# A change to a kernel

A Trainium2 kernel in Tile. Each change is traced through the code before it is run; then its result is given, and at the end why.

## The inputs

From the reference program:

~~~python
D_MODEL = 1024
BATCH = 1
SEQ = 512
DEPTH = 1
CHUNK = 64
QBLK = 128
N_MIXERS = 4
N_MEM = 256
ATT_HEADS = 16
ATT_HD = D_MODEL // ATT_HEADS
ML_HEADS = 4
ML_DK = D_MODEL // 2 // ML_HEADS
ML_DV = D_MODEL // ML_HEADS
GLA_HEADS = 4
GLA_DK = D_MODEL // 2 // GLA_HEADS
GLA_DV = D_MODEL // GLA_HEADS
GLA_RANK = 16
GLA_TAU = 16.0
XA_HEADS = 4
XA_HD = D_MODEL // XA_HEADS
D_FF = 2816
CONV_W = 3
DN_ALPHA = (2.0 * DEPTH) ** 0.25
DN_BETA = (8.0 * DEPTH) ** -0.25
LN_EPS = 1e-5
RMS_EPS = 1e-6
FOX_F_BIAS = 2.0
ML_F_BIAS = 3.0
SB_IN = 3 * D_MODEL
FOX_IN = 3 * D_MODEL + ATT_HEADS
ML_WIDTHS = [ML_HEADS * ML_DK, ML_HEADS * ML_DK, ML_HEADS * ML_DV, ML_HEADS * ML_DV, ML_HEADS, ML_HEADS]
GLA_WIDTHS = [GLA_HEADS * GLA_DK, GLA_HEADS * GLA_DK, GLA_HEADS * GLA_DV, GLA_HEADS * GLA_DV, GLA_RANK]
F32 = jnp.float32
HEAD_A = 64
N_HEADS_A = 8
C_A = N_HEADS_A * HEAD_A
R_DECAY = 64
R_ICLR = 64
R_VRES = 32
GN_EPS = HEAD_A * 1e-5
C_B = 512
C_C = 512
N_POOL_GROUPS = 4
def setup_inputs(seed=0):
    out = dict(first_inputs(seed))
    for name, value in second_inputs(seed + 1).items():
        if name != "x":
            out[name + "_2"] = value
    return out
def setup_inputs(seed=0):
    import zlib
    import numpy as np
    out = dict(_drawn_inputs(seed))
    spreads = {}
    factors = {'ffn_conv_b': 4.148,
     'rwkv_w_up_2': 28.766,
     'rwkv_a0_2': 4.333,
     'rwkv_k_k_2': 13.595,
     'rwkv_gn_b_2': 7.606,
     'rwkv_k_a_2': 2.693}
    for name, (base, spread) in spreads.items():
        noise = np.random.default_rng([zlib.crc32(name.encode()), seed]).standard_normal(out[name].shape)
        drawn = base * np.exp(spread * noise) if base else spread * noise
        out[name] = __import__('jax').numpy.asarray(drawn.astype(out[name].dtype))
    for name, factor in factors.items():
        out[name] = (out[name] * factor).astype(out[name].dtype)
    return out
~~~

## The kernel

This version passes the check below. Parts that the changes do not touch are left out, as marked.

~~~python
import math
from contextlib import ExitStack
import concourse.bass as bass
import concourse.tile as tile
from concourse import mybir
from concourse._compat import with_exitstack
from concourse.masks import make_identity
F32 = mybir.dt.float32
F32R = mybir.dt.float32r
I32 = mybir.dt.int32
AF = mybir.ActivationFunctionType
ALU = mybir.AluOpType
PSUM = bass.MemoryType.PSUM
P = 128
S = 512
D = 1024
KC = D // P
NT = S // P
M = 256
HD = 64
NPAIR = 8
FF = 2816
NF = FF // P
ALPHA = 2.0 ** 0.25
LN_EPS = 1e-5
RMS_EPS = 1e-6
MAGIC = 0x5F3759DF
COLS = {}
_at = 0
for _n, _w in (("ffw0", 2 * NF), ("ffw1", 2 * NF), ("ffw2", 2 * NF), ("ffb", 2 * NF), ("mu", 17), ("w0", 4), ("a0", 4),
               ("k_k", 4), ("k_a", 4), ("r_k", 4), ("gn_w", 4), ("gn_b", 4), ("cw0", 4), ("cw1", 4), ("cw2", 4),
# ... lines 32 to 34 left out
C0 = float(math.exp(-0.5))
GN_EPS = 64e-5
def f32(ap):
    return ap.bitcast(F32)
class Split:
    def __init__(self, hi, lo):
        self.hi, self.lo = hi, lo
@with_exitstack
def model_kernel(ctx: ExitStack, tc: tile.TileContext, a: dict, out: bass.AP, dbg: dict):
    nc = tc.nc
    stop = dbg.get("stop")
    V, G, A, T = nc.vector, nc.gpsimd, nc.scalar, nc.tensor
    ctx.enter_context(tc.manual_schedule())
    const = ctx.enter_context(tc.tile_pool(name="const", bufs=1))
    wp = ctx.enter_context(tc.tile_pool(name="wp", bufs=1))
    big = ctx.enter_context(tc.tile_pool(name="big", bufs=1))
    sm = ctx.enter_context(tc.tile_pool(name="sm", bufs=1))
    psp = ctx.enter_context(tc.tile_pool(name="psp", bufs=1, space=PSUM))
    ALLS = slice(None)
    tok = lambda t: slice(t * P, (t + 1) * P)
    rows = lambda c: slice(32 * c, 32 * c + 32)
    hrow = lambda e: slice(HD * e, HD * e + HD)
    c3 = lambda x: x.rearrange("p (c t) -> p c t", t=32)
    def bank(tag, name, shape=None):
        return psp.tile(shape or [P, S], F32, tag=tag, bufs={"g": 3, "a": 2, "b": 2, "c": 1}[tag], name=name)
    def bigt(name, shape, dt=F32R):
        return big.tile(shape, dt, tag="B", bufs=5, name=name)
    def big_split(name, shape):
        return Split(bigt(name + "h", shape), bigt(name + "l", shape))
# ... lines 64 to 72 stand in the diff
            return False
        raws[i] = wp.tile([P, 1024], F32, tag="wr", bufs=RAW, name="wr")
        nc.sync.dma_start(raws[i], units[i])
        loaded[0] += 1
# ... lines 77 to 89 stand in the diff
    def w_take():
        i = taken[0]
        taken[0] += 1
        while i not in ready:
            w_load()
            if not w_conv():
                assert i in ready, "no room for the weights"
        return ready.pop(i)
    def w_done(n=1):
# ... lines 99 to 105 stand in the diff
        return Split(w.hi.rearrange("p (k n) -> p k n", k=k, n=n), w.lo.rearrange("p (k n) -> p k n", k=k, n=n))
    back = []
    clock = [0]
    QUANT = dbg.get("quant", 1700)
    def tick():
        pump()
        for b in list(back):
            if b[1] > 0:
                b[1] -= 1
                continue
            try:
                b[1] = (next(b[0]) or 1) - 1
            except StopIteration:
# ... lines 119 to 124 stand in the diff
    def mm(ps, l, r, start, stop):
        T.matmul(ps, l, r, start=start, stop=stop)
        clock[0] += max(r.shape[-1], 256) / 2.4
        if clock[0] >= QUANT:
            clock[0] = 0
            return True
        return False
    def mm3(ps, pairs, start=True, stop=True, ticks=True):
        n = len(pairs)
        for z in range(3):
            for j, (l, r) in enumerate(pairs):
                due = mm(ps, (l.hi, l.hi, l.lo)[z], (r.hi, r.lo, r.hi)[z], start=start and z == 0 and j == 0,
                         stop=stop and z == 2 and j == n - 1)
                if due and ticks:
                    tick()
    def split_from(ps, hi, lo):
        A.copy(hi, ps)
        V.tensor_tensor(lo, ps, f32(hi), ALU.subtract)
    def split_to(x, hi, lo):
        A.copy(hi, x)
        G.tensor_tensor(lo, x, f32(hi), ALU.subtract)
        return Split(hi, lo)
    def gemm_T(ps, w, x, t0=0, t1=S):
        wv = view(w, KC, P)
        mm3(ps, [(sub(wv, ALLS, k), sub(x, ALLS, k, slice(t0, t1))) for k in range(KC)])
    def chunk(x, n=S, tag="g"):
        ps = bank(tag, "ps_chunk")
        gemm_T(ps[:, 0:n], w_take(), x, 0, n)
        w_done()
        return ps
    def chunks_by_halves(tags, x, between):
        pss = [bank(t, "ps_lead") for t in tags]
        ws = [w_take() for _ in tags]
        for h in range(2):
            for c, (ps, w) in enumerate(zip(pss, ws)):
                gemm_T(ps[:, h * 256:(h + 1) * 256], w, x, h * 256, (h + 1) * 256)
                if h == 0:
                    between(c)
                else:
                    w_done()
# ... lines 165 to 183 stand in the diff
        return colp[:, o:o + n]
    def row_param(make, src, name):
        t = make(name, [P, D])
# ... lines 187 to 204 stand in the diff
    merge_units = lambda n: [u for d in range(0, 8, 2)
                             for u in (a["w_in"][41 + 8 * n + d], a["w_br"][n, d // 2], a["w_in"][42 + 8 * n + d])]
    units += merge_units(1)
    units += [a["w_in"][4 * n + p] for p in (2, 3) for n in range(3)]
    units += [a["w_in"][c + i] for i in range(4) for c in (33, 37)]
# ... lines 210 to 216 stand in the diff
    at_ctx = ExitStack()
    at = at_ctx.enter_context(tc.tile_pool(name="at", bufs=1))
    def att(tag, bufs, name, shape=None, dt=F32):
        return at.tile(shape or [P, S], dt, tag=tag, bufs=bufs, name=name)
    def load_x(k):
        x_raw[k] = att("w", 5, "xr")
        nc.scalar.dma_start(x_raw[k], a["xT"][k])
    def conv_x(k):
# ... lines 225 to 230 stand in the diff
    w_load()
    w_load()
    conv_x(0)
    w_conv()
    for k in range(1, KC):
        if k + 3 < KC:
            load_x(k + 3)
        conv_x(k)
        if k == 3:
            w_conv()
    colp = const.tile([P, a["cols"].shape[1]], F32, name="colp")
    nc.scalar.dma_start(colp, a["cols"])
    ident = const.tile([P, P], F32, name="ident")
    make_identity(nc, ident)
    masks = at.tile([P, 3, S], F32, name="masks")
    G.memset(masks, 0.0)
    for m, o in [(0, 0), (0, 384), (1, 384), (2, 128), (2, 384)]:
        G.affine_select(out=masks[:, m, o:o + P], in_=masks[:, m, o:o + P], pattern=[[-1, P]],
                        compare_op=ALU.is_gt, fill=1.0, base=0, channel_multiplier=1)
    def gemm_qk():
        ps = chunk(xT)
        r = Split(att("qk", 8, "qkh", dt=F32R), att("qk", 8, "qkl", dt=F32R))
        split_from(ps, r.hi, r.lo)
        return r
    vws = []
    def gemm_v(vs, t):
        if not vws:
            vws.extend(view(w_take(), 4, 256) for _ in range(2))
        ps = bank("g", "ps_v", [P, 2, 2, HD])
        mm3(ps.rearrange("p a b d -> p (a b d)"),
            [(sub(xT, ALLS, k, tok(t)), sub(vws[k // 4], ALLS, k % 4)) for k in range(KC)])
        if t == NT - 1:
            vws.clear()
            w_done(2)
        v = att("v", 8, "v", [P, 2, 4, HD], F32R)
        A.copy(v[:, :, 0::3, :], ps)
        V.tensor_tensor(v[:, :, 1:3, :], ps, f32(v[:, :, 0::3, :]), ALU.subtract)
        vs.append(v)
    def attention(hp, q, k, vs):
        w, wT = {}, {}
        def scores(ps, e, i, o):
            n = (i + 1) * P
            mm3(ps[:, o:o + n], [(sub(q, hrow(e), tok(i)), sub(k, hrow(e), slice(0, n)))], ticks=False)
        def weights_of(pss, m):
            keep = att("keep", 2, "keep")
            n = S // len(pss)
            for j, ps in enumerate(pss):
                A.activation(keep[:, j * n:(j + 1) * n], ps[:, 0:n], AF.Sigmoid, scale=-0.125)
# ... lines 279 to 281 left out
            G.tensor_tensor(t[:, 0:S - 1], r[:, 1:S], r[:, 0:S - 1], ALU.subtract)
            zero = {0: t[:, 127:512:384], 1: t[:, 511:512], 2: t[:, 255:512:256]}[m]
            G.memset(zero, 0.0)
            return t
        def group(parts):
            ps = bank("b", "ps_t", [P, 4, P])
            s = Split(att("wth", 5, "wth", dt=F32R), att("wtl", 5, "wtl", dt=F32R))
            for n, (e, i, j) in enumerate(parts):
                src, o = w[e, i]
                T.transpose(ps[:, n], src[:, o + j * P:o + (j + 1) * P], ident)
                wT.setdefault((e, j), (s, n))
            split_from(ps.rearrange("p a b -> p (a b)"), s.hi, s.lo)
        pss = [bank("a", "ps_s") for _ in range(2)]
        for e in range(2):
            scores(pss[e], e, 1, 0)
        t = weights_of(pss, 2)
        w[0, 1], w[1, 1] = (t, 0), (t, 256)
        yield
        for e in range(2):
            ps = bank("a", "ps_s")
# ... lines 302 to 305 left out
            yield
            ps = bank("a", "ps_s")
            scores(ps, e, 3, 0)
            w[e, 3] = (weights_of([ps], 1), 0)
            yield
        def values(e):
            ps = bank("c", "ps_o")
            for j in range(4):
                s, n = wT[e, j]
                wid = (4 - j) * P
                lhs = vs[j][:, hp % 2, 2 * e:2 * e + 2, :].rearrange("p a d -> p (a d)")
                for z, part in enumerate((s.hi, s.lo)):
                    T.matmul(ps[:, j * P:S], lhs, part[:, n * P:n * P + wid],
                             start=(j == 0 and z == 0), stop=(j == 3 and z == 1))
            own, oth = hrow(e), hrow(1 - e)
            A.copy(tmp[own], ps[oth])
            V.tensor_tensor(y[own], ps[own], tmp[own], ALU.add)
        group([(0, i, 0) for i in range(4)])
        group([(0, 1, 1), (0, 2, 1), (0, 3, 1), (0, 3, 3)])
        yield
        group([(0, 2, 2), (0, 3, 2), (1, 2, 2), (1, 3, 2)])
        yield
        group([(1, i, 0) for i in range(4)])
        group([(1, 1, 1), (1, 2, 1), (1, 3, 1), (1, 3, 3)])
        y, tmp = att("y", 1, "y"), att("yt", 1, "yt")
        yield
        values(0)
        yield
        values(1)
        split_to(y, yT.hi[:, hp], yT.lo[:, hp])
    vs = {0: [], 1: [], 2: [], 3: []}
    for hp in range(NPAIR):
        if hp and hp % 2 == 0:
            for t in (2, 3):
                gemm_v(vs[hp // 2], t)
        q = gemm_qk()
        k = gemm_qk()
        if hp == 0:
            for t in range(NT):
                gemm_v(vs[0], t)
        elif hp % 2 and hp < 7:
            for t in (0, 1):
# ... lines 348 to 353 stand in the diff
        nc.scalar.dma_start(m_raw[i], a["memT"][2 * i:2 * i + 2].rearrange("k p m -> p k m"))
    memT = bigt("memT", [P, 2, KC, M])
    memT = Split(memT[:, 0], memT[:, 1])
    for i in range(4):
        A.copy(memT.hi[:, 2 * i:2 * i + 2], m_raw[i])
        V.tensor_tensor(memT.lo[:, 2 * i:2 * i + 2], m_raw[i], f32(memT.hi[:, 2 * i:2 * i + 2]), ALU.subtract)
    kT = bigt("kT", [P, 2, KC, M])
    kT = Split(kT[:, 0], kT[:, 1])
    for c in range(KC):
        ps = chunk(memT, M)
        split_from(ps[:, 0:M], kT.hi[:, c], kT.lo[:, c])
    drain()
    def dump(tiles):
        for k, t in enumerate(tiles):
            nc.sync.dma_start(out[k], t)
    if stop == "y1":
        for k in range(NPAIR):
            t = att("keep", 2, "dbg")
            V.tensor_tensor(t, f32(yT.hi[:, k]), f32(yT.lo[:, k]), ALU.add)
# ... lines 373 to 376 left out
    hres = bigt("hres", [P, NT, D], F32)
    for t in range(NT):
        nc.scalar.dma_start(hres[:, t], a["x"][t])
    stats = {}
    def half(t, n):
        return hres[:, t, n * 512:(n + 1) * 512]
    def row_stats(t, n):
        if n == 0:
            stats[t] = sm.tile([P, 2, 6], F32, tag="bn", bufs=4, name="bn")
        V.bn_stats(stats[t][:, n], half(t, n))
    def add_residual(ps, t, n, scale=ALPHA):
        if scale is None:
            V.tensor_tensor(half(t, n), half(t, n), ps, ALU.add)
        else:
            V.scalar_tensor_tensor(half(t, n), half(t, n), scale, ps, ALU.mult, ALU.add)
    def moments(t):
        mv = sm.tile([P, 2], F32, tag="mv", bufs=4, name="mv")
        V.bn_aggr(mv, stats[t])
        return mv
    def layer_norm(pool, t, g, b):
        mv = moments(t)
        rs = rsqrt(mv[:, 1:2], LN_EPS)
# ... lines 399 to 454 stand in the diff
        pss = [bank("g", "ps_v2") for _ in range(2)]
        for k in range(KC):
            for m in range(2):
# ... lines 458 to 465 stand in the diff
    if stop == "h1":
        dump([hres[:, t] for t in range(NT)])
        xa_ctx.close()
        return
    qT = big_split("qT", [P, KC, S])
    oT = {}
    def memory_head(h):
        pT = Split(four("pTh", [P, 2, S], F32R), four("pTl", [P, 2, S], F32R))
        prs = []
        for t0 in (0, 2):
            ps = bank("a", "ps_z", [P, 2, M])
            for u in range(2):
                mm3(ps[:, u], [(sub(qT, ALLS, 2 * h + c, tok(t0 + u)), sub(kT, ALLS, 2 * h + c)) for c in range(2)],
                    ticks=False)
            mx, nm, sums, ri = (sm.tile([P, 2], F32, tag=n, bufs=4, name=n) for n in ("mx", "nm", "sums", "ri"))
            V.reduce_max(mx, ps, mybir.AxisListType.X)
            V.tensor_scalar(nm, mx, -1.0 / 16, None, ALU.mult)
            e = xa.tile([P, 2, M], F32, tag="e", bufs=2, name="e")
            for u in range(2):
                A.activation(e[:, u], ps[:, u], AF.Exp, scale=1.0 / 16, bias=nm[:, u:u + 1], accum_out=sums[:, u:u + 1])
            V.reciprocal(ri, sums)
            for u in range(2):
                G.tensor_scalar(e[:, u], e[:, u], ri[:, u:u + 1], None, ALU.mult)
            prs.append(e)
            yield
        for t0, pr in zip((0, 2), prs):
            ps = bank("b", "ps_pT", [P, 2, 2, P])
            for u in range(2):
                for m in range(2):
                    T.transpose(ps[:, m, u], pr[:, u, m * P:(m + 1) * P], ident)
            d = (ALLS, ALLS, slice(t0 * P, (t0 + 2) * P))
            split_from(ps.rearrange("p m u t -> p m (u t)"), pT.hi[d], pT.lo[d])
            yield
        for c in range(2):
            ps = bank("c", "ps_o2")
            o = h * 256 + c * P
            mm3(ps, [(sub(vm, ALLS, m, slice(o, o + P)), sub(pT, ALLS, m)) for m in range(2)], ticks=False)
# ... lines 503 to 511 stand in the diff
        if c % 2:
# ... lines 513 to 530 stand in the diff
        return
# ... lines 532 to 538 stand in the diff
        cw = lambda r: col(f"ffw{r}", j)
        c = ff.tile([P, S], F32, tag="c", bufs=3, name="c")
        A.activation(c, ps, AF.Identity, scale=cw(2), bias=col("ffb", j))
        for r in (1, 0):
            V.scalar_tensor_tensor(c[:, 2 - r:S], ps[:, 0:S - 2 + r], cw(r), c[:, 2 - r:S], ALU.mult, ALU.add)
        return c
# ... lines 545 to 559 stand in the diff
            for isv in range(2):
                ps = lead.pop(0) if lead else chunk(hT)
                cs.append(conv(f + NF * isv, ps))
# ... lines 563 to 594 stand in the diff
                for f in range(f0, f1):
                    if (f - f0) % 2 == 0:
                        w = view(w_take(), 2, 512)
                    for t in range(NT):
                        mm3(pss[t], [(sub(gv[f], ALLS, tok(t)), sub(w, ALLS, (f - f0) % 2))], start=f == f0, stop=f == f1 - 1)
                    if (f - f0) % 2:
                        w_done()
                for t in range(NT):
                    finish_down(t, n, pss[t])
    if stop == "x2":
# ... lines 605 to 613 stand in the diff
    def temp(name, shape=None, dt=F32):
# ... lines 615 to 657 stand in the diff
        ps = proj_in()
        s = make(name)
        A.activation(s, ps, AF.Identity, scale=om[:, j:j + 1])
        V.scalar_tensor_tensor(s[:, 1:S], ps[:, 0:S - 1], col("mu", j), s[:, 1:S], ALU.mult, ALU.add)
        return s
    def silu(x, name, ps=False):
        sg = temp(name + "_s")
        A.activation(sg, x, AF.Sigmoid)
        (V if ps else G).tensor_tensor(sg, x, sg, ALU.mult)
        return sg
    NB2 = 2
    misc = bigt("misc", [P, 16, 2, P], F32)
    ar = misc[:, 0:8].rearrange("p (q z h) e d -> p q z (h e d)", q=2, z=2)
    u = misc[:, 8:12]
    st = [misc[:, 12 + z] for z in range(2)]
    dk = misc[:, 14]
    wa = b2.tile([P, S], F32, name="wa")
    pc = b2.tile([P, NB2, 16, 1], F32, name="pc")
    rkv, bvs, keep = {}, {}, {}
    def rwkv_pair(p, ab):
        r, k, v = rkv.pop(p)
        q = p % NB2
        sg, ai = slot("sg"), slot("ai")
        for z, (o, b) in enumerate(((sg, "w0"), (ai, "a0"))):
            ps = bank("b", "ps_wa")
            T.matmul(ps, wup[hrow(z), tok(p)], wa[hrow(z)], start=True, stop=True)
            A.activation(o, ps, AF.Sigmoid, bias=col(b, p))
        sq = slot("sq")
        A.activation(sq, k, AF.Square, scale=col("k_k", p))
        cs = slot("cs")
        V.tensor_tensor_scan(cs, reset.rearrange("p c t -> p (c t)"), sg, 0.0, ALU.mult, ALU.add)
        yield 2
        ps = bank("b", "ps_ss")
        for t in range(NT):
            T.matmul(ps[:, 2 * t:2 * t + 2], sq[:, tok(t)], bd1[:, :, 0], start=True, stop=True)
        ss = sm.tile([P, 8], F32, tag="ss", bufs=2, name="ss")
        V.tensor_scalar(ss, ps[:, 0:8], 1e-24, None, ALU.max)
        ri = rsqrt(ss, 0.0)
        rb = slot("rb", [P, 8, HD])
        A.copy(rb, ri.unsqueeze(2).to_broadcast([P, 8, HD]))
        km = slot("km")
        A.activation(km, ai, AF.Identity, scale=col("k_a", p), bias=oka[:, p:p + 1])
        G.tensor_tensor(km, k, km, ALU.mult)
        dec = b2.tile([P, 16, 33], F32, tag="dec", bufs=1, name="dec")
        G.memset(dec[:, :, 0:1], 1.0)
        A.activation(dec[:, :, 1:33], c3(cs), AF.Exp, scale=-C0)
        inv = slot("inv")
        A.activation(inv, cs, AF.Exp, scale=C0)
        yield 2
        ps = bank("b", "ps_ri")
        for t in range(NT):
            T.transpose(ps[:, tok(t)], rb[:, 2 * t:2 * t + 2].rearrange("p a b -> p (a b)"), ident)
        kk = slot("kk")
        V.scalar_tensor_tensor(kk, k, col("k_k", p), ps, ALU.mult, ALU.mult)
        rk = slot("rk")
        V.scalar_tensor_tensor(rk, r, col("r_k", p), km, ALU.mult, ALU.mult)
        G.tensor_copy(pc[:, q], dec[:, :, 32:33])
        V.tensor_tensor(c3(ar[:, q, 0]), c3(kk), dec[:, :, 0:32], ALU.mult)
        G.tensor_tensor(c3(ar[:, q, 1]), c3(r), dec[:, :, 1:33], ALU.mult)
        yield 2
        ps = bank("b", "ps_rk")
        T.matmul(ps, bd1.rearrange("p a b -> p (a b)"), rk, start=True, stop=True)
# ... lines 720 to 725 left out
        G.tensor_tensor(kt, km, inv, ALU.mult)
        last = pc[:, q].to_broadcast([P, 16, 32])
# ... lines 728 to 762 left out
    def rwkv_steps(b):
# ... lines 764 to 796 left out
        def chunk_solve(p, n):
            src = keep[p][0][0] if n == 0 else avs.pop(p)
# ... lines 799 to 839 left out
        for g in range(16):
# ... lines 841 to 868 left out
            mv = sm.tile([P, 4, 2], F32, tag="gmv", bufs=2, name="gmv")
# ... lines 870 to 899 left out
        ps = proj_in()
        cu = temp("cu")
        A.copy(cu, ps)
        ps = proj_in()
        V.tensor_tensor(cu, ps, cu, ALU.mult)
        y = temp("cy")
        A.activation(y, cu, AF.Identity, scale=col("cw2", i))
        for r in (1, 0):
            V.scalar_tensor_tensor(y[:, 2 - r:S], cu[:, 0:S - 2 + r], col(f"cw{r}", i), y[:, 2 - r:S], ALU.mult, ALU.add)
        ps = proj_in()
# ... lines 910 to 915 left out
        ps = proj_in()
# ... lines 917 to 930 left out
        ps = bank("g", "ps_mix")
# ... lines 932 to 934 left out
    def merge(n):
# ... lines 936 to 939 left out
        for d in range(KC):
# ... lines 941 to 947 left out
            mm3(ps, [(sub(wv, ALLS, d % 2, k), y[k]) for k in range(4)])
            if d % 2:
                w_done()
            if n == 1:
                V.tensor_tensor(merged[:, d], ps, g, ALU.mult)
            else:
                V.tensor_tensor(g, ps, g, ALU.mult)
                G.tensor_tensor(merged[:, d], merged[:, d], g, ALU.add)
# ... lines 956 to 959 left out
    ps = proj_in()
    A.activation(wa, ps, AF.Identity, scale=om[:, 16:17])
    V.scalar_tensor_tensor(wa[:, 1:S], ps[:, 0:S - 1], col("mu", 16), wa[:, 1:S], ALU.mult, ALU.add)
    A.activation(wa[0:64], wa[0:64], AF.Tanh)
    def rwkv_in(b):
        drain()
        beside(rwkv_steps(b))
# ... lines 967 to 976 left out
    pw = quad("pw", [P, 2, 4, P], F32R)
# ... lines 978 to 982 left out
    drain()
    for p in range(4):
        rwkv_out(p)
    if stop == "ya":
        for p in range(4):
            t = slot("dbg")
            V.tensor_tensor(t, f32(ya[p].hi), f32(ya[p].lo), ALU.add)
            nc.sync.dma_start(out[p], t)
        return
    mg = {}
    def fin(d):
        if not mg:
            mg["s"] = big_split("mg", [P, KC, S])
        A.copy(mg["s"].hi[:, d], mT["t"][:, d])
        G.tensor_tensor(mg["s"].lo[:, d], mT["t"][:, d], f32(mg["s"].hi[:, d]), ALU.subtract)
    post = quad("post", [P, D])
    nc.scalar.dma_start(post, a["post_w"][0].partition_broadcast(P))
    merge(0)
    xr = bigt("xr", [P, NT, D], F32)
    for t in range(NT):
        nc.scalar.dma_start(xr[:, t], x2[t])
    oh = [slot(f"oh{t}") for t in range(NT)]
    def finish_out(t, n, ps):
        if n == 0:
            stats[t] = sm.tile([P, 2, 6], F32, tag="bn", bufs=4, name="bn")
            A.copy(oh[t], ps)
        V.bn_stats(stats[t][:, n], ps)
        if n == 0:
            return
        mv = moments(t)
        ms = sm.tile([P, 1], F32, tag="ms", bufs=4, name="ms")
        V.scalar_tensor_tensor(ms, mv[:, 0:1], mv[:, 0:1], mv[:, 1:2], ALU.mult, ALU.add)
        rs = rsqrt(ms, RMS_EPS)
        for z, src in ((0, oh[t]), (1, ps)):
            cs = slice(512 * z, 512 * z + 512)
            f = temp("fin")
# ... lines 1019 to 1025 stand in the diff
    r = {}
    def cols(w):
        k, n = w.shape
        return w.reshape(k // P, P, n // P, P).transpose(2, 1, 0, 3).reshape(n // P, P, k)
    def rows(w, n, kc):
        k, m = w.shape
        return w.reshape(k // (P * kc), kc, P, m // n, n).transpose(3, 0, 2, 1, 4).reshape(m // n, k // (P * kc), P, kc * n)
    def tok(x):
        return x.T.reshape(x.shape[1] // P, P, x.shape[0])
    x, mem = i["x"][0], i["mem"][0]
    r["xT"] = tok(x)
    r["x"] = x.reshape(NT, P, D)
    r["memT"] = tok(mem)
    sb = i["sb_win"][0]
    r["w_qk"] = cols(sb[:, :2 * D])
    r["w_v"] = rows(sb[:, 2 * D:], 256, 4)
    r["w_o"] = rows(i["mix_wo"][0], 512, 2)
    r["w_xk"] = cols(i["xa_wkv"][0][:, :D])
    r["w_xv"] = rows(i["xa_wkv"][0][:, D:], 512, 2)
    r["w_xq"] = cols(i["xa_wq"][0])
    r["w_xo"] = rows(i["xa_wo"][0], 512, 2)
    r["w_up"] = cols(i["ffn_up"][0])
    r["w_dn"] = rows(i["ffn_down"][0], 512, 2)
# ... lines 1049 to 1054 left out
    r["cols"] = np.concatenate([v.reshape(-1, P).T for v in vecs] + [inv], axis=1)
# ... lines 1056 to 1058 left out
    r["w_out"] = rows(s("w_out"), 512, 2)
    r["w_up"], r["w_ff"] = s("rwkv_w_up"), r["w_up"]
    r["a_up"] = s("rwkv_a_up")
    r["pool_w"] = s("pool_w")
    r["pre_w"], r["post_w"] = i["pre_norm_w_2"], i["post_norm_w_2"]
    r["ln_g"] = i["ln_g"][0]
    r["ln_b"] = i["ln_b"][0]
    return {k: np.ascontiguousarray(v) for k, v in r.items()}
def build(nc, arrays, out_shape, dbg):
    args = {n: nc.dram_tensor(f"in_{n}_dram", v.shape, mybir.dt.from_np(v.dtype), kind="ExternalInput").ap()
# ... lines 1069 to 1072 left out
def kernel(**inputs):
    import concourse.bacc as _bacc
    from concourse.bass_utils import run_bass_kernel_spmd as _run
    nc = _bacc.Bacc("TRN2", target_bir_lowering=False, num_devices=1)
    arrays = pack(inputs)
    build(nc, arrays, (1, S, D), {})
    r = _run(nc, [{f"in_{n}_dram": v for n, v in arrays.items()}], core_ids=[0])
    return r.results[0]["out_0_dram"]
~~~

## The check

Each version is built for the chip and then run in the instruction-level simulator with its race detector on. The run must end, and the outputs must be finite and agree with the reference within bounds. A version can fail by a data race, a semaphore race, a deadlock, NaN or inf, wrong values, a read of memory that it has not written, or a refusal by the build. The simulator fills memory that was never written with NaN and refuses most reads of bytes that still belong to an earlier tile. Tile gives a tile its slot at its first write; tiles of one tag take their slots in the order in which the code first writes them, while other ready work may be reordered; a deadlock over slots is found when the kernel is built.

## Change 1, to the kernel above

~~~diff
--- before.py
+++ after.py
@@ -64,9 +64,11 @@
     def sub(s, *idx):
         return Split(s.hi[idx], s.lo[idx])
     units = []
-    loaded, conved, taken, freed = [0], [0], [0], [0]
-    raws, ready = {}, {}
+    spare_units = set()
+    loaded, conved, taken, ringed, freed = [0], [0], [0], [0], [0]
+    raws, ready, spare = {}, {}, []
     RAW, CONV = 2, 4
+    ahead, lo_of = [2], [V]
     def w_load():
         i = loaded[0]
         if i >= len(units) or i >= conved[0] + RAW:
@@ -77,13 +79,21 @@
         return True
     def w_conv():
         i = conved[0]
-        if i >= loaded[0] or i >= freed[0] + CONV:
+        if i >= loaded[0]:
             return False
+        if i in spare_units:
+            if not spare:
+                return False
+            w = spare.pop(0)
+        elif ringed[0] >= freed[0] + CONV:
+            return False
+        else:
+            w = Split(wp.tile([P, 1024], F32R, tag="wh", bufs=CONV, name="wh"),
+                      wp.tile([P, 1024], F32R, tag="wl", bufs=CONV, name="wl"))
+            ringed[0] += 1
         raw = raws.pop(i)
-        w = Split(wp.tile([P, 1024], F32R, tag="wh", bufs=CONV, name="wh"),
-                  wp.tile([P, 1024], F32R, tag="wl", bufs=CONV, name="wl"))
         A.copy(w.hi, raw)
-        V.tensor_tensor(w.lo, raw, f32(w.hi), ALU.subtract)
+        lo_of[0].tensor_tensor(w.lo, raw, f32(w.hi), ALU.subtract)
         ready[i] = w
         conved[0] += 1
         return True
@@ -99,7 +109,7 @@
         freed[0] += n
     def pump():
         w_load()
-        if conved[0] < taken[0] + 2:
+        if conved[0] < taken[0] + ahead[0]:
             w_conv()
         w_load()
     def view(w, k, n):
@@ -119,6 +129,9 @@
                 back.remove(b)
     def drain():
         while back:
+            tick()
+    def until(done):
+        while not done():
             tick()
     def beside(gen, wait=0):
         back.append([gen, wait])
@@ -165,19 +178,18 @@
         return pss
     def rsqrt(v, eps):
         n = v.shape[1]
-        new = lambda name, dt=F32: sm.tile([P, n], dt, tag=f"rs{n}", bufs=8, name=name)
-        ve, yi, y, t = new("rs_v"), new("rs_i", I32), new("rs_y"), new("rs_t")
+        new = lambda name: sm.tile([P, n], F32, tag=f"rs{n}", bufs=12, name=name)
+        ve, nv, y, t = new("rs_v"), new("rs_n"), new("rs_y"), new("rs_t")
         V.tensor_scalar(ve, v, eps, None, ALU.add)
-        V.tensor_scalar(yi, ve.bitcast(I32), 1, None, ALU.logical_shift_right)
-        V.tensor_scalar(y.bitcast(I32), yi, -1, MAGIC, ALU.mult, ALU.add)
+        V.tensor_scalar(nv, v, eps, -0.5, ALU.add, ALU.mult)
+        V.tensor_scalar(y.bitcast(I32), ve.bitcast(I32), -0.5, float(MAGIC), ALU.mult, ALU.add)
         for _ in range(3):
             if n == 1:
-                V.scalar_tensor_tensor(t, y, ve, y, ALU.mult, ALU.mult)
+                V.scalar_tensor_tensor(t, y, nv, y, ALU.mult, ALU.mult)
             else:
                 V.tensor_tensor(t, y, y, ALU.mult)
-                V.tensor_tensor(t, t, ve, ALU.mult)
-            V.tensor_scalar(t, t, -0.5, 1.5, ALU.mult, ALU.add)
-            V.tensor_tensor(y, y, t, ALU.mult)
+                V.tensor_tensor(t, t, nv, ALU.mult)
+            V.scalar_tensor_tensor(y, t, 1.5, y, ALU.add, ALU.mult)
         return y
     def col(name, j=0, n=1):
         o = COLS[name] + j
@@ -187,18 +199,27 @@
         nc.scalar.dma_start(t, src.partition_broadcast(P))
         return t
     parts = [(0, 14), (14, 22)]
+    def rows_units(name, *steps):
+        for n, cs in steps:
+            for c in cs:
+                if n:
+                    spare_units.add(len(units))
+                units.append(a[name][n, c])
     for hp in range(NPAIR):
         qk = [a["w_qk"][hp], a["w_qk"][NPAIR + hp]]
         v = lambda g: [a["w_v"][g, 0], a["w_v"][g, 1]]
         units += qk + v(0) if hp == 0 else qk + v((hp + 1) // 2) if hp % 2 and hp < 7 else qk
     units += [a["w_xk"][c] for c in range(8)]
-    units += [a["w_o"][n, c] for n in range(2) for c in range(4)]
+    rows_units("w_o", (0, range(4)), (1, range(4)))
     units += [a["w_xv"][n, c] for n in range(2) for c in range(4)]
     units += [a["w_xq"][c] for c in range(8)]
-    units += [a["w_xo"][n, c] for n in range(2) for c in range(4)]
+    rows_units("w_xo", (0, range(3)), (1, range(3)), (0, [3]), (1, [3]))
     for f0, f1 in parts:
         units += [a["w_ff"][j] for c in range(f0, f1) for j in (c, NF + c)]
-        units += [a["w_dn"][n, c] for n in range(2) for c in range(f0 // 2, f1 // 2)]
+        if f1 == NF:
+            rows_units("w_dn", *[(n, range(f0 // 2, f1 // 2)) for n in range(2)])
+        else:
+            units += [a["w_dn"][n, c] for n in range(2) for c in range(f0 // 2, f1 // 2)]
     units += [a["w_in"][16]]
     units += [a["w_in"][4 * n + p] for p in (0, 1) for n in range(3)]
     units += [a["w_in"][c + i] for i in range(4) for c in (21, 25, 17, 29)]
@@ -210,7 +231,7 @@
     units += merge_units(2)
     units += [a["w_in"][12 + p] for p in range(4)]
     units += merge_units(0)
-    units += [a["w_out"][n, c] for n in range(2) for c in range(4)]
+    rows_units("w_out", (0, range(4)), (1, range(4)))
     xT = big_split("xT", [P, KC, S])
     yT = big_split("yT", [P, NPAIR, S])
     x_raw = {}
@@ -225,6 +246,25 @@
         xr = x_raw.pop(k)
         A.copy(xT.hi[:, k], xr)
         V.tensor_tensor(xT.lo[:, k], xr, f32(xT.hi[:, k]), ALU.subtract)
+    om = const.tile([P, 17], F32, name="om")
+    oka = const.tile([P, 4], F32, name="oka")
+    bd1 = const.tile([P, 2, HD], F32, name="bd1")
+    tri = const.tile([P, 2, 32], F32, name="tri")
+    wup = const.tile([P, 512], F32, name="wup")
+    def small_constants():
+        V.tensor_scalar(om, col("mu", 0, 17), -1.0, 1.0, ALU.mult, ALU.add)
+        V.tensor_scalar(oka, col("k_a", 0, 4), -1.0, 1.0, ALU.mult, ALU.add)
+        nc.scalar.dma_start(wup[0:64], a["w_up"])
+        nc.scalar.dma_start(wup[64:128], a["a_up"])
+        G.memset(bd1, 0.0)
+        for e in range(2):
+            G.memset(bd1[hrow(e), e], 1.0)
+        G.memset(tri, 1.0)
+        for c in range(4):
+            for z in range(2):
+                v = tri[rows(c), z]
+                G.affine_select(out=v, in_=v, pattern=[[1, 32]], compare_op=ALU.is_gt if z == 0 else ALU.is_ge,
+                                fill=0.0, base=0, channel_multiplier=-1)
     w_load()
     for k in range(4):
         load_x(k)
@@ -348,6 +388,7 @@
                 gemm_v(vs[(hp + 1) // 2], t)
         drain()
         beside(attention(hp, q, k, vs[hp // 2]))
+    small_constants()
     m_raw = []
     for i in range(4):
         m_raw.append(att("qk", 8, "mr", [P, 2, M]))
@@ -399,56 +440,70 @@
         tmp = pool.tile([P, D], F32, tag="lnt", bufs=1, name="lnt")
         V.scalar_tensor_tensor(tmp, hres[:, t], mv[:, 0:1], g, ALU.subtract, ALU.mult)
         V.scalar_tensor_tensor(hres[:, t], tmp, rs, b, ALU.mult, ALU.add)
-    def to_T(src, hT, t):
+    def to_T(src, hT, t, c, diag=None):
+        ps = bank("b", "ps_hT", [P, 4, P])
+        for k in range(4):
+            s = src[:, (4 * c + k) * P:(4 * c + k + 1) * P]
+            if diag is None:
+                T.transpose(ps[:, k], s, ident)
+            else:
+                T.matmul(ps[:, k], s, diag, start=True, stop=True)
+        d = (ALLS, slice(4 * c, 4 * c + 4), tok(t))
+        split_from(ps, hT.hi[d], hT.lo[d])
+    PLAN = [((0, 1), 0, 0, 8), ((0,), 1, 0, 8), ((1,), 1, 0, 8)] + [((t,), n, 0, 8) for t in (2, 3) for n in range(2)]
+    def gemm_rows(x, finish, room, plan=PLAN):
+        spare.extend(room)
+        ahead[0], lo_of[0] = 4, G
+        ws = {}
+        pss = {}
+        for step in plan:
+            if callable(step):
+                step()
+                continue
+            ts, n, k0, k1 = step
+            for k in range(k0, k1):
+                if (n, k // 2) not in ws:
+                    ws[n, k // 2] = view(w_take(), 2, 512)
+                for t in ts:
+                    if k == 0:
+                        pss[t, n] = bank("g", "ps_rows")
+                    mm3(pss[t, n], [(sub(x(k), ALLS, tok(t)), sub(ws[n, k // 2], ALLS, k % 2))], start=k == 0, stop=k == 7)
+                if k % 2 and n == 0 and ts[-1] == 3:
+                    w_done()
+            if k1 == 8:
+                for t in ts:
+                    finish(t, n, pss.pop((t, n)))
+        ahead[0], lo_of[0] = 2, V
+    def spare_in(h, l):
+        h, l = (x.rearrange("p a b -> p (a b)").rearrange("p (u n) -> p u n", n=1024) for x in (h, l))
+        return [Split(h[:, i], l[:, i]) for i in range(4)]
+    turned = set()
+    def turn(src, hT, t, diag=None):
         for c in range(2):
-            ps = bank("b", "ps_hT", [P, 4, P])
-            for k in range(4):
-                T.transpose(ps[:, k], src[:, (4 * c + k) * P:(4 * c + k + 1) * P], ident)
-            d = (ALLS, slice(4 * c, 4 * c + 4), tok(t))
-            split_from(ps, hT.hi[d], hT.lo[d])
-    def gemm_rows(x, finish, early=None, late=None, tags0="ggaa", n_units=4, k0=0, acc=False):
-        nk = 2 * n_units
-        lhs = lambda k, t: sub(x(k), ALLS, tok(t))
-        ws = [view(w_take(), 2, 512) for _ in range(n_units)]
-        pss = {}
-        order = [(t0, k) for t0 in (0, 2) for k in range(nk)]
-        if early is not None:
-            order = [(t0, k) for t0 in (0, 2) for k in range(early)] + [(t0, k) for t0 in (0, 2) for k in range(early, nk)]
-        for t0, k in order:
-            for t in (t0, t0 + 1):
-                if k == 0:
-                    pss[t] = bank(tags0[t], "ps_rows")
-                mm3(pss[t], [(lhs(k, t), sub(ws[k // 2], ALLS, k % 2))], start=k == 0, stop=k == nk - 1)
-            if t0 == 2 and k % 2:
-                w_done()
-            if k == nk - 1:
-                for t in (t0, t0 + 1):
-                    finish(t, 0, pss[t])
-        ws = [view(w_take(), 2, 512) for _ in range(n_units)]
-        for t in range(NT):
-            ps = bank("g", "ps_rows")
-            for k in range(nk):
-                mm3(ps, [(lhs(k, t), sub(ws[k // 2], ALLS, k % 2))], start=k == 0, stop=k == nk - 1)
-                if t == NT - 1 and k % 2:
-                    w_done()
-            finish(t, 1, ps)
-            if late is not None and t:
-                late(t - 1)
+            to_T(src, hT(), t, c, diag)
+            if c == 0:
+                yield
+        turned.add(t)
     xa_ctx = ExitStack()
     xa = xa_ctx.enter_context(tc.tile_pool(name="xa", bufs=1))
     def four(name, shape, dt=F32):
         return xa.tile(shape, dt, tag="four", bufs=2, name=name)
     ln_g, ln_b = row_param(four, a["ln_g"][0], "ln_g"), row_param(four, a["ln_b"][0], "ln_b")
-    hT = Split(*[xa.tile([P, KC, S], F32R, tag="hT", bufs=2, name=f"h1T{z}") for z in range(2)])
-    def finish_norm(pool, ln_g, ln_b):
+    xa_big = lambda name: xa.tile([P, KC, S], F32R, tag="hT", bufs=2, name=name)
+    hT = Split(xa_big("h1Th"), xa_big("h1Tl"))
+    def finish_norm(pool, gb, hT):
         def finish(t, n, ps):
             add_residual(ps, t, n)
             row_stats(t, n)
             if n == 1:
-                layer_norm(pool, t, ln_g, ln_b)
+                layer_norm(pool, t, *gb)
+                beside(turn(hres[:, t], hT, t), 4)
         return finish
-    gemm_rows(lambda k: sub(yT, ALLS, k), finish_norm(xa, ln_g, ln_b), late=lambda t: to_T(hres[:, t], hT, t))
-    vm = xa.tile([P, 2, 2, D], F32R, name="vm")
+    def eight(name, shape):
+        return xa.tile(shape, F32R, tag="eight", bufs=2, name=name)
+    gemm_rows(lambda k: sub(yT, ALLS, k), finish_norm(xa, (ln_g, ln_b), lambda: hT),
+              spare_in(eight("wxh", [P, 8, 512]), eight("wxl", [P, 8, 512])))
+    vm = eight("vm", [P, 2, 2, D])
     vm = Split(vm[:, 0], vm[:, 1])
     for n in range(2):
         ws = [view(w_take(), 2, 512) for _ in range(4)]
@@ -458,8 +513,6 @@
                 mm3(pss[m], [(sub(memT, ALLS, k, tok(m)), sub(ws[k // 2], ALLS, k % 2))], start=k == 0, stop=k == KC - 1)
             if k % 2:
                 w_done()
-            if n == 0 and k == 5:
-                to_T(hres[:, 3], hT, 3)
         for m in range(2):
             d = (ALLS, m, slice(n * 512, (n + 1) * 512))
             split_from(pss[m], vm.hi[d], vm.lo[d])
@@ -503,9 +556,11 @@
             split_from(ps, oT[2 * h + c].hi, oT[2 * h + c].lo)
             if c == 0:
                 yield
-    for i, t in enumerate((bigt("oT0", [P, 4, 2, S]), xa.tile([P, 4, 2, S], F32R, name="oT1"))):
+    for i, t in enumerate((bigt("oT0", [P, 4, 2, S]), eight("oT1", [P, 4, 2, S]))):
         for c in range(4):
             oT[4 * i + c] = Split(t[:, c, 0], t[:, c, 1])
+    until(lambda: len(turned) == NT)
+    turned.clear()
     for c in range(KC):
         ps = chunk(hT)
         split_from(ps, qT.hi[:, c], qT.lo[:, c])
@@ -513,18 +568,19 @@
             if c > 1:
                 drain()
             beside(memory_head(c // 2))
+    gb = []
+    def after_heads():
+        drain()
+        gb.extend(row_param(four, a[n][1], n) for n in ("ln_g", "ln_b"))
+    room = spare_in(xa_big("wxh"), xa_big("wxl"))
     h2 = {}
-    def late2(t):
-        if "s" not in h2:
-            h2["s"] = big_split("h2T", [P, KC, S])
-        to_T(hres[:, t], h2["s"], t)
-    ln = {}
-    def finish2(t, n, ps):
-        if not ln:
-            ln["gb"] = row_param(four, a["ln_g"][1], "ln_g"), row_param(four, a["ln_b"][1], "ln_b")
-        finish_norm(xa, *ln["gb"])(t, n, ps)
-    gemm_rows(lambda k: oT[k], finish2, early=6, late=late2)
-    hT = h2["s"]
+    def h2T():
+        if not h2:
+            h2["t"] = big_split("h2T", [P, KC, S])
+        return h2["t"]
+    gemm_rows(lambda k: oT[k], finish_norm(xa, gb, h2T), room,
+              [((0, 1), 0, 0, 6), ((0,), 1, 0, 6), after_heads, ((0, 1), 0, 6, 8), ((0,), 1, 6, 8)] + PLAN[2:])
+    hT = h2T()
     if stop == "h2":
         dump([hres[:, t] for t in range(NT)])
         xa_ctx.close()
@@ -532,7 +588,16 @@
     xa_ctx.close()
     ff_ctx = ExitStack()
     ff = ff_ctx.enter_context(tc.tile_pool(name="ff", bufs=1))
-    ln_g, ln_b = (row_param(lambda n, s: ff.tile(s, F32, name=n), a[n][2], n) for n in ("ln_g", "ln_b"))
+    ff_row = lambda n, s: ff.tile(s, F32, name=n)
+    ln_g, ln_b = (row_param(ff_row, a[n][2], n) for n in ("ln_g", "ln_b"))
+    pre = row_param(ff_row, a["pre_w"][0], "pre")
+    dram = ctx.enter_context(tc.tile_pool(name="dram", bufs=1, space=bass.MemoryType.DRAM))
+    x2 = dram.tile([NT, P, D], F32, name="x2")
+    h3 = {}
+    def h3T():
+        if not h3:
+            h3["t"] = big_split("h3T", [P, KC, S])
+        return h3["t"]
     gv = {}
     gv_big = {}
     def conv(j, ps):
@@ -545,15 +610,19 @@
     def gated(f, cg, cv):
         A.activation(cg, cg, AF.Gelu_apprx_tanh)
         G.tensor_tensor(cv, cg, cv, ALU.mult)
-        i = f - (0 if f < 14 else 14)
-        if i < 8:
-            if i % 4 == 0:
-                gv_big[i // 4] = bigt("gvb", [P, 4, 2, S])
-            g = gv_big[i // 4][:, i % 4]
+        if f < 8:
+            if f % 4 == 0:
+                gv_big[f // 4] = bigt("gvb", [P, 4, 2, S])
+            g = gv_big[f // 4][:, f % 4]
         else:
-            g = ff.tile([P, 2, S], F32R, tag="gv", bufs=6, name="gv")
+            g = ff.tile([P, 2, S], F32R, tag="gv", bufs=8, name="gv")
         gv[f] = split_to(cv, g[:, 0], g[:, 1])
-    lead = chunks_by_halves("ggga", hT, lambda c: late2(3) if c == 1 else None)
+    def halves_ready(c):
+        if c == 3:
+            until(lambda: len(turned) == NT)
+    until(lambda: {0, 1} <= turned)
+    lead = chunks_by_halves("ggga", hT, halves_ready)
+    turned.clear()
     for pi, (f0, f1) in enumerate(parts):
         for f in range(f0, f1):
             cs = []
@@ -563,32 +632,31 @@
             gated(f, *cs)
         last = pi == 1
         def finish_down(t, n, ps):
-            if n == 1 and last:
-                add_residual(ps, t, n, None)
-                row_stats(t, 1)
-                finish_block(t)
-            else:
-                add_residual(ps, t, n, None if last else ALPHA)
-                if last:
-                    row_stats(t, 0)
+            add_residual(ps, t, n, None if last else ALPHA)
+            if last:
+                row_stats(t, n)
+                if n == 1:
+                    layer_norm(ff, t, ln_g, ln_b)
+                    if stop != "x2":
+                        beside(second_in(t, *second_norm(t)), 4)
+        def second_norm(t):
+            nc.scalar.dma_start(x2[t], hres[:, t])
+            sq = ff.tile([P, D], F32, tag="sq", bufs=1, name="sq")
+            ms = sm.tile([P, 1], F32, tag="ms", bufs=4, name="ms")
+            A.activation(sq, hres[:, t], AF.Square, accum_out=ms)
+            hp = ff.tile([P, D], F32, tag="hp", bufs=2, name="hp")
+            G.tensor_tensor(hp, hres[:, t], pre, ALU.mult)
+            return ms, hp
+        def second_in(t, ms, hp):
+            ms2 = sm.tile([P, 1], F32, tag="ms2", bufs=4, name="ms2")
+            V.tensor_scalar(ms2, ms, 1.0 / D, None, ALU.mult)
+            nx = rsqrt(ms2, RMS_EPS)
+            diag = ff.tile([P, P], F32, tag="diag", bufs=2, name="diag")
+            V.tensor_scalar(diag, ident, nx, None, ALU.mult)
+            yield 2
+            yield from turn(hp, h3T, t, diag)
         if last:
-            nx = {}
-            def finish_block(t):
-                mv = moments(t)
-                rs = rsqrt(mv[:, 1:2], LN_EPS)
-                nb = sm.tile([P, 1], F32, tag="nb", bufs=4, name="nb")
-                V.scalar_tensor_tensor(nb, mv[:, 0:1], -1.0, rs, ALU.mult, ALU.mult)
-                h = hres[:, t]
-                A.activation(h, h, AF.Identity, scale=rs, bias=nb)
-                V.tensor_tensor(h, h, ln_g, ALU.mult)
-                G.tensor_tensor(h, h, ln_b, ALU.add)
-                sq = ff.tile([P, D], F32, tag="lnt", bufs=1, name="sq")
-                ms = sm.tile([P, 1], F32, tag="ms", bufs=4, name="ms")
-                A.activation(sq, h, AF.Square, accum_out=ms)
-                ms2 = sm.tile([P, 1], F32, tag="ms2", bufs=4, name="ms2")
-                V.tensor_scalar(ms2, ms, 1.0 / D, None, ALU.mult)
-                nx[t] = rsqrt(ms2, RMS_EPS)
-            gemm_rows(lambda k: gv[f0 + k], finish_down, n_units=4)
+            gemm_rows(lambda k: gv[f0 + k], finish_down, spare_in(bigt("wxh", [P, 8, 512]), bigt("wxl", [P, 8, 512])))
         else:
             for n in range(2):
                 pss = [bank(t, "ps_d") for t in ("aabb" if n == 0 else "gggc")]
@@ -605,9 +673,11 @@
         dump([hres[:, t] for t in range(NT)])
         ff_ctx.close()
         return
+    until(lambda: {0, 1} <= turned)
+    hT = h3T()
+    lead = chunks_by_halves("ggga", hT, halves_ready)
+    drain()
     ff_ctx.close()
-    dram = ctx.enter_context(tc.tile_pool(name="dram", bufs=1, space=bass.MemoryType.DRAM))
-    x2 = dram.tile([NT, P, D], F32, name="x2")
     b2 = ctx.enter_context(tc.tile_pool(name="b2", bufs=1))
     def slot(name, shape=None, dt=F32):
         return b2.tile(shape or [P, S], dt, tag="p", bufs=26, name=name)
@@ -615,43 +685,9 @@
         return b2.tile(shape or [P, S], dt, tag="e", bufs=4, name=name)
     def quad(name, shape, dt=F32):
         return b2.tile(shape, dt, tag="q4", bufs=3, name=name)
-    om = const.tile([P, 17], F32, name="om")
-    V.tensor_scalar(om, col("mu", 0, 17), -1.0, 1.0, ALU.mult, ALU.add)
-    oka = const.tile([P, 4], F32, name="oka")
-    V.tensor_scalar(oka, col("k_a", 0, 4), -1.0, 1.0, ALU.mult, ALU.add)
-    bd1 = const.tile([P, 2, HD], F32, name="bd1")
     reset = b2.tile([P, 16, 32], F32, name="reset")
-    tri = const.tile([P, 2, 32], F32, name="tri")
-    wup = b2.tile([P, 512], F32, name="wup")
-    nc.scalar.dma_start(wup[0:64], a["w_up"])
-    nc.scalar.dma_start(wup[64:128], a["a_up"])
-    pre = quad("pre", [P, D])
-    nc.scalar.dma_start(pre, a["pre_w"][0].partition_broadcast(P))
-    hT = big_split("h3T", [P, KC, S])
-    def second_in(t):
-        nc.scalar.dma_start(x2[t], hres[:, t])
-        tmp = quad("rmt", [P, D])
-        V.scalar_tensor_tensor(tmp, hres[:, t], nx[t], pre, ALU.mult, ALU.mult)
-        to_T(tmp, hT, t)
-    second_in(0)
-    second_in(1)
-    def small_constants():
-        G.memset(bd1, 0.0)
-        for e in range(2):
-            G.memset(bd1[hrow(e), e], 1.0)
-        G.memset(reset, 1.0)
-        G.memset(reset[:, :, 0:1], 0.0)
-        G.memset(tri, 1.0)
-        for c in range(4):
-            for z in range(2):
-                v = tri[rows(c), z]
-                G.affine_select(out=v, in_=v, pattern=[[1, 32]], compare_op=ALU.is_gt if z == 0 else ALU.is_ge,
-                                fill=0.0, base=0, channel_multiplier=-1)
-    def between4(c):
-        if c in (1, 2):
-            second_in(c + 1)
-    lead = chunks_by_halves("ggga", hT, between4)
-    small_constants()
+    G.memset(reset, 1.0)
+    G.memset(reset[:, :, 0:1], 0.0)
     def proj_in():
         return lead.pop(0) if lead else chunk(hT)
     def shifted(j, name, make):
@@ -1019,7 +1055,7 @@
             V.scalar_tensor_tensor(f, src, rs, post[:, cs], ALU.mult, ALU.mult)
             (V if z else G).tensor_tensor(f, f, xr[:, t, cs], ALU.add)
             nc.sync.dma_start(out[0, tok(t), cs], f)
-    gemm_rows(lambda k: sub(mg["s"], ALLS, k), finish_out)
+    gemm_rows(lambda k: sub(mg["s"], ALLS, k), finish_out, spare_in(bigt("wxh", [P, 8, 512]), bigt("wxl", [P, 8, 512])))
 def pack(inputs):
     import numpy as np
     i = {k: np.asarray(v) for k, v in inputs.items()}
~~~

### Trace

1. Hunks in order.
- Weights: `spare_units`, `ringed` and `spare` let some units skip the `wh`/`wl` ring; `ahead` and `lo_of` set depth and engine.
- `until` ticks until a condition holds.
- `rsqrt`: new integer seed, negated half operand, tag `rs{n}` from 8 to 12 bufs.
- Unit order: `rows_units` for w_o, w_xo, the second w_dn part and w_out.
- `small_constants` moves ahead; `wup` moves from b2 to const.
- `to_T` does half a row block, optionally by a diagonal matmul; `turn` is a background generator.
- `gemm_rows` follows PLAN, using three "g" banks.
- xa tag "eight" holds wxh, wxl, vm, oT1; room for w_xo comes from tag "hT".
- ff gains `pre`, `sq`, `hp`, `diag`; gv has 8 bufs; h3T is built inside the last down projection.
- w_out takes room from "B".

2. Does the unit order match the takes? Default PLAN takes n=0 units 0..3 in its first step and n=1 units 0..3 in its second, as w_o, w_dn and w_out list them. For w_xo the units run 0:0-2, 1:0-2, 0:3, 1:3. The steps `((0, 1), 0, 0, 6)`, `((0,), 1, 0, 6)`, then two steps with k 6..8 take exactly that sequence. The part 14..22 gives c = 7..10, four units per n. It matches.

3. Can `w_take` hit its assert? Ring units are the four of n=0: `ringed` reaches `freed + 4`, which is allowed since all earlier ones were freed. `spare_in` gives four Splits of 1024 from 8*512 elements, and four spare units pop them. The next ring unit waits for `w_done`, which runs at step `((3,), 0)` on k = 1, 3, 5, 7: four times. Before the phase, `spare` is empty and `w_conv` returns False without losing the raw tile. Four pops per phase leave none over for the next. Closed.

4. PSUM. Step 1 holds two "g" banks, step 2 the third; finish of (0,0) and (1,0) comes before step 2 in the default plan. In the w_xo plan three are open when `after_heads` drains, and the heads use only a, b and c. The later (1,1) takes a bank after finish reads the first. The four diagonal matmuls in one "b" bank each use start=True on disjoint columns; the Trainium skill's PSUM page says start clears bits over the bank but not data, and nothing accumulates afterwards. Closed.

5. Is k < 6 of the w_xo product ready? At c = 7 `drain` finishes head 2 and head 3 is queued, so oT[0..5] are written; oT[6], oT[7] are written by the end of the drain in `after_heads`, before k 6. `gb` is filled there too, before any `finish` calls `layer_norm(pool, t, *gb)`. The two `four` tiles of head 3 are no longer needed by then. Good.

6. Closures: `lambda: hT` reads a name rebound later. `until(lambda: len(turned) == NT)` completes all four turns before qT, well before `hT = h2T()`. The set is cleared after it. For h2T, the first halves need turns {0,1}, and `halves_ready(3)` runs before h = 1. Every awaited turn is already in `back`, so `until` ends. xa closes with turns pending, but they touch hres, h2T, ident and PSUM only. For h3T, `drain()` precedes `ff_ctx.close()`, so hp and diag are used in time.

7. "B" slots, five of 16 KiB. During w_xo: hres, oT0, qT pair, kT; after the heads the h2T pair takes two of the last three. gvb 0 takes the third and gvb 1 follows oT0. Part 2 now writes gv only: six tiles from part 1, then eight; the first two take fresh slots, the others wait on the part 1 down product, emitted earlier. wxh/wxl follow the two gvb tiles, and the h3T pair follows h2T, last read by the part 2 chunks. At w_out the live set is mg pair, xr, wx pair: five. The producers in the left-out merge lines end before that product. Tag "eight" goes wxh, wxl, vm, oT1; vm and oT1 follow w_o's readers. No cycle.

8. `hp` has two bufs: is turn 0 emitted before `second_norm(2)` writes the third? Each matmul of N=512 adds 213.3, so a tick comes every 8; a (t, n) step has 24, three ticks. Between finish(0,1) and finish(2,1) lie steps (1,1), (2,0), (2,1): nine ticks. Turn 0 waits through ticks 1-4, at 5 makes diag and yields 2, 6 counts down, 7 and 8 transpose both halves. Eight of nine: done. For t=1 to t=3 there are (2,0), (2,1), (3,0), (3,1): twelve ticks. `diag` follows the same spacing and holds. It closes by one tick.

9. `rsqrt`: t = -0.5·v·y², then (t + 1.5)·y: Newton's step. The seed is MAGIC - 0.5·bits. The Trainium skill's DVE operand page says immediates are fp32 and the ALU is fp32, so integer input is converted and -0.5 stays fractional; rounding of low bits costs little before three steps. With 12 bufs three calls fit, and each y is consumed at once.

10. Diagonal: out[d,t] = sum over p of hp[p,d]·diag[p,t] = hres·pre·nx, transposed. `ms` is written by `accum_out`, scaled by 1/D, before use. x2[t] is stored from hres after `layer_norm`. All as the removed block computed.

11. Constants: `small_constants` runs after colp's DMA and `rows` there is the partition lambda; om, oka, bd1, tri and wup are written long before use. `reset` is set right after its tile. The Pool subtraction in `w_conv` touches SBUF only, legal for that engine.

12. Space: xa = four 8 + hT 32 + eight 32 + e 4 + lnt 4 = 80 KiB, unchanged. ff = 12 + c 6 + gv 32 + lnt 4 + sq 4 + hp 8 + diag 1 = 67, below xa. big 80 and wp 40 are fixed. const grows 2048 bytes by wup, and sm by a few hundred bytes. The visible sum for xa is 204800 bytes for the three pools, plus roughly 4.5 KiB const and 2.4 KiB sm: about 207 of the 208 KiB in the Trainium skill's SBUF page. The at pool and the full column list are partly left out, so its total cannot be formed; this stays a residual risk, not a finding.

13. No fault follows from the printed lines. The riskiest new access is the third `hp` write, closed by the nine ticks before finish(2,1) against eight needed; second is the tight SBUF sum. The forecast is that the version passes.

Verdict before the run: it passes the check (chance of passing: 82 in 100).

### Result

The version passed the check.

## Why change 1 passed

A near version deadlocked:

~~~text
DeadlockException: Deadlock detected!
Tile pTh_3706 (needed by I-3777, InstTensorCopy from kernel.py::154) is waiting for a slot of tag 'four' of pool 'xa' (bufs=2); all of that tag's slots are held by ln_b_3690, ln_g_3688.
Tile wr_3789 (needed by I-3790, InstDMACopy from kernel.py::77) is waiting for a slot of tag 'wr' (without tag= or offset=, a tile's tag is its name) of pool 'wp' (bufs=2); all of that tag's slots are held by wr_3739, wr_3770.
If the tiles on a line above must be live at the same time, raise bufs= for their tag or give some of them another tag.
  line 1111, in kernel: build(nc, arrays, (1, S, D), {})
  line 1104, in build: with tile.TileContext(nc) as tc:
~~~

From that version to this one (the hunks that bear on the fault; 3 others are left out):

~~~diff
--- before.py
+++ after.py
@@ -492,15 +492,15 @@
     xa_big = lambda name: xa.tile([P, KC, S], F32R, tag="hT", bufs=2, name=name)
     hT = Split(xa_big("h1Th"), xa_big("h1Tl"))
-    def finish_norm(pool, ln_g, ln_b, hT):
+    def finish_norm(pool, gb, hT):
         def finish(t, n, ps):
             add_residual(ps, t, n)
             row_stats(t, n)
             if n == 1:
-                layer_norm(pool, t, ln_g, ln_b)
+                layer_norm(pool, t, *gb)
                 beside(turn(hres[:, t], hT, t), 4)
         return finish
     def eight(name, shape):
         return xa.tile(shape, F32R, tag="eight", bufs=2, name=name)
-    gemm_rows(lambda k: sub(yT, ALLS, k), finish_norm(xa, ln_g, ln_b, lambda: hT),
+    gemm_rows(lambda k: sub(yT, ALLS, k), finish_norm(xa, (ln_g, ln_b), lambda: hT),
               spare_in(eight("wxh", [P, 8, 512]), eight("wxl", [P, 8, 512])))
     vm = eight("vm", [P, 2, 2, D])
@@ -569,5 +569,8 @@
                 drain()
             beside(memory_head(c // 2))
-    ln_g, ln_b = row_param(four, a["ln_g"][1], "ln_g"), row_param(four, a["ln_b"][1], "ln_b")
+    gb = []
+    def after_heads():
+        drain()
+        gb.extend(row_param(four, a[n][1], n) for n in ("ln_g", "ln_b"))
     room = spare_in(xa_big("wxh"), xa_big("wxl"))
     h2 = {}
@@ -576,6 +579,6 @@
             h2["t"] = big_split("h2T", [P, KC, S])
         return h2["t"]
-    gemm_rows(lambda k: oT[k], finish_norm(xa, ln_g, ln_b, h2T), room,
-              [((0, 1), 0, 0, 6), ((0,), 1, 0, 6), drain, ((0, 1), 0, 6, 8), ((0,), 1, 6, 8)] + PLAN[2:])
+    gemm_rows(lambda k: oT[k], finish_norm(xa, gb, h2T), room,
+              [((0, 1), 0, 0, 6), ((0,), 1, 0, 6), after_heads, ((0, 1), 0, 6, 8), ((0,), 1, 6, 8)] + PLAN[2:])
     hT = h2T()
     if stop == "h2":
~~~

The easiest place to break is tag `four` of pool `xa`, with two slots. `memory_head` takes both for `pTh` and `pTl`, and the second layer norm's gain and bias rows need the same two. `beside(memory_head(c // 2))` only queues the last head, so its `pTh` and `pTl` tiles are made later, when ticks run it.

The near version called `row_param(four, ...)` right after that loop. `ln_g` and `ln_b` were therefore first written before head 3's tiles and took both slots. They are read last by `layer_norm`, which follows the w_xo product. That product needs head 3's `oT`, and those need `pTh`. The message shows this: `pTh` waits for tag `four`, held by `ln_b` and `ln_g`. The `wr` line is likely a knock-on.

In this version `after_heads` calls `drain()` first and only then `gb.extend(row_param(four, ...))`. The plan runs it after the k 0 to 6 steps and before k 6 to 8, so head 3 has been emitted whole, and `finish_norm` unpacks `*gb` later, when `finish` runs. The deciding rule, that tiles of one tag are first written in code order, comes from the check's description; the two slots come from `bufs=2`.

On a chip. No chip run of this version is shown, and a pass in the simulator leaves that open.

The trace in hindsight. Step 5 decides it: it puts the filling of `gb` after the drain and notes that head 3's "two four tiles" are finished by then, which is the protection the near version lacked, though the step does not spell out the cycle. Recounting step 8 gives a tick every 8 matmuls (8 × 512 / 2.4 = 1706.7, above 1700), nine ticks before the third `hp` write and eight needed, as stated. Step 12 rests partly on left-out lines and on estimates for const and sm; the pass settles that the space fits in the build. Step 7's merge producers also stand in left-out lines; the pass settles that no slot cycle arises there.

To carry over. When rows share a small tag with a generator that is only queued, check whether their first write comes before the generator's tiles, and whether their last reader needs that generator's output.
